# A change to a kernel

A Trainium2 kernel in raw Bass. Each change is traced through the code before it is run; then its result is given, and at the end why.

## The inputs

From the reference program:

~~~python
D_MODEL = 1024
BATCH = 1
SEQ = 512
DEPTH = 1
MIX_WIDTH = D_MODEL
SB_WIDTH = D_MODEL // 2
SB_HEADS = 8
SB_HEAD_DIM = SB_WIDTH // SB_HEADS
POOL_WIDTH = MIX_WIDTH - SB_WIDTH
POOL_WINDOWS = (2, 4, 8, 16)
POOL_GROUPS = len(POOL_WINDOWS)
POOL_GROUP_DIM = POOL_WIDTH // POOL_GROUPS
IN_WIDTH = 3 * SB_WIDTH + POOL_WIDTH
D_FF = -(-8 * D_MODEL // (3 * 256)) * 256
Q_BLOCK = 128
N_MOD = 6
EPS = 1e-6
CHUNK = 64
SSD_EXPAND = 2
SSD_INNER = SSD_EXPAND * D_MODEL
SSD_HEAD_DIM = 64
SSD_HEADS = SSD_INNER // SSD_HEAD_DIM
SSD_GROUPS = 4
SSD_HPG = SSD_HEADS // SSD_GROUPS
SSD_STATE = 128
SSD_CONV = 4
SSD_XBC = SSD_INNER + 2 * SSD_GROUPS * SSD_STATE
SCONV_DIM = D_MODEL
SCONV_K = 3
FFN_HIDDEN = ((8 * D_MODEL + 767) // 768) * 256
IN_SIZES = (SSD_INNER, SSD_XBC, SSD_HEADS, SCONV_DIM, SCONV_DIM, SCONV_DIM, D_MODEL, D_MODEL)
IN_DIM = sum(IN_SIZES)
IN_SPLITS = tuple(int(v) for v in np.cumsum(IN_SIZES)[:-1])
_drawn_inputs = setup_inputs
def setup_inputs(seed=0):
    out = dict(first_inputs(seed))
    for name, value in second_inputs(seed + 1).items():
        if name != "x":
            out[name + "_2"] = value
    return out
def setup_inputs(seed=0):
    import zlib
    import numpy as np
    out = dict(_drawn_inputs(seed))
    spreads = {}
    factors = {'b_cond': 2.863, 'ssd_conv_b_2': 8.0, 'ssd_norm_w_2': 2.842, 'norm_ffn_w_2': 2.799}
    for name, (base, spread) in spreads.items():
        noise = np.random.default_rng([zlib.crc32(name.encode()), seed]).standard_normal(out[name].shape)
        drawn = base * np.exp(spread * noise) if base else spread * noise
        out[name] = __import__('jax').numpy.asarray(drawn.astype(out[name].dtype))
    for name, factor in factors.items():
        out[name] = (out[name] * factor).astype(out[name].dtype)
    return out
~~~

## The kernel

This version passes the check below. Parts that the changes do not touch are left out, as marked.

~~~python
from contextlib import ExitStack
import concourse.bass as bass
from concourse import mybir
F32 = mybir.dt.float32
F32R = mybir.dt.float32r
ALU = mybir.AluOpType
ACT = mybir.ActivationFunctionType
P = 128
T = 512
D = 1024
KT = D // P
FT = 2816 // P
NCH = T // P
EPS = 1e-6
RING = 4
R0 = 4
LEAD = 3
# ... lines 18 to 23 left out
HALF = (slice(0, T // 2), slice(T // 2, T))
POOL_L = (5, 7)
# ... lines 26 to 36 left out
U_IN, U_OUT, U_GU1, U_DN1 = 0, 16, 24, 68
# ... lines 38 to 43 left out
def beside(kind, m):
    return [(part, m) for part in PARTS_OF[kind]]
# ... lines 46 to 63 left out
JOINTS = 4
# ... lines 65 to 67 left out
PIECES_OUT = [(m, slice(0, T)) for m in range(4)] + [(m, c) for c in HALF for m in range(4, KT)]
PIECES_DN = [(m, slice(0, T)) for m in range(KT - 1)] + [(KT - 1, c) for c in HALF]
N_OUT, N_DN = len(PIECES_OUT), len(PIECES_DN)
V_OUT = 1
V_DN1 = V_OUT + N_OUT + 1
# ... lines 73 to 90 left out
def hybrid_blocks(nc, w8, w22, wcond, wdt, wpool, vecs, cons, atts, sels, xin, out):
# ... lines 92 to 94 left out
    def sem(name):
        return ctx.enter_context(nc.semaphore(name))
    with ctx:
        con = sb("con", [P, NC])
        abc_a = sb("abc_a", [P, 2, T])
# ... lines 100 to 108 left out
        rr = sb("rr", [P, T])
# ... lines 110 to 116 left out
        gffn = sb("gffn", [P, KT])
# ... lines 118 to 142 left out
        def phase_f(a):
            with ExitStack() as s:
                t = dict(mix2=a("mix2", [P, KT, T], F32, s))
            t.update(h2h=a("h2h", [P, KT, T], F32R), h2l=a("h2l", [P, KT, T], F32R), fh1=a("fh1", [P, FT, T], F32R),
                     fl1=a("fl1", [P, FT, T], F32R), hth=a("hth", [P, RING, T // 2]))
# ... lines 148 to 153 left out
        mix2, h2h, h2l, fh1, fl1, hth, sqx, sg1, ff1, wdtr = region(phase_f)
# ... lines 155 to 195 left out
        (x_re, h3h, h3l, yh, vh, vl, cb, pr, cv, yl, yy, mh, ml, sga, ta, sgb, dt, dte, da, dta, ea, atok, toend, dec, cbm,
         btok, atg, xr, cx, th, xs, xdt, xde, seg, st, wdt2, twice, eab, yb, gz, abc_b) = region(phase_e)
        PR = ctx.enter_context(nc.psum_tensor("PR", [P, 4, T], F32))
        AX = ctx.enter_context(nc.psum_tensor("AX", [P, 4, T], F32))
        AXf = AX[:, :, :].rearrange("p a b -> p (a b)")
        raw_in = [sem(f"raw_in{j}") for j in range(RING)]
        cond_in = [sem(f"cond_in{j}") for j in range(RING)]
        s_vec, s_con, s_att, s_wp, s_wdt, s_out, out_ready = map(
            sem, ("s_vec", "s_con", "s_att", "s_wp", "s_wdt", "s_out", "out_ready"))
        s_x = [sem(f"s_x{e}") for e in range(2)]
        s_keep, s_back, wd_zero, dtt_ready, dtr_done = map(sem, ("s_keep", "s_back", "wd_zero", "dtt_ready", "dtr_done"))
        hi_ready, lo_ready, unit_used, cond_used = map(sem, ("hi_ready", "lo_ready", "unit_used", "cond_used"))
        cvec_ready, mod_ready, msum_done, shift_ready, bias_ready, scale_step = map(
            sem, ("cvec_ready", "mod_ready", "msum_done", "shift_ready", "bias_ready", "scale_step"))
        xa_scalar, xa_vector, xa_low, xa_full, h1_ready = map(sem, ("xa_scalar", "xa_vector", "xa_low", "xa_full", "h1_ready"))
        rows_taken, bias_done, q_whole = map(sem, ("rows_taken", "bias_done", "q_whole"))
# ... lines 212 to 217 stand in the diff
        qkl_ready = sem("qkl_ready")
        late_ready, z_done, az_ready, e_ready, l_ready, sp_ready, sph_ready, spl_ready = map(
            sem, ("late_ready", "z_done", "az_ready", "e_ready", "l_ready", "sp_ready", "sph_ready", "spl_ready"))
        mask_done, cum_done, w_ready, pv_done, mixh_ready, mixl_ready = map(
            sem, ("mask_done", "cum_done", "w_ready", "pv_done", "mixh_ready", "mixl_ready"))
        pad_zero, pstep, pooled_ready, pooly_done, poolh_ready, pooll_ready = map(
            sem, ("pad_zero", "pstep", "pooled_ready", "pooly_done", "poolh_ready", "pooll_ready"))
        gs_ready, us_ready = map(sem, ("gs_ready", "us_ready"))
        mix_ready, sg_ready, ff_ready, fh_ready, fl_ready = map(
            sem, ("mix_ready", "sg_ready", "ff_ready", "fh_ready", "fl_ready"))
        c_ready, pr_ready, cstep, cv_ready, vh_ready, vl_ready, sgb_ready, mrg_ready = map(
            sem, ("c_ready", "pr_ready", "cstep", "cv_ready", "vh_ready", "vl_ready", "sgb_ready", "mrg_ready"))
        xr_ready, tap, conv_ready, bc_ready, dt_done, dt_v, dt_a, acum_done, atok_ready = map(
            sem, ("xr_ready", "tap", "conv_ready", "bc_ready", "dt_done", "dt_v", "dt_a", "acum_done", "atok_ready"))
        cb_done, btr_done, rows_done, rows_ready, cbm_ready, btok_ready = map(
            sem, ("cb_done", "btr_done", "rows_done", "rows_ready", "cbm_ready", "btok_ready"))
        rows_kept = sem("rows_kept")
        abc_in = [sem(f"abc_in{j}") for j in range(2)]
        th_ready, xs_ready, xtr_done, xdt_ready, xde_ready, seg_ready, ex_ready, sc_ready = map(
            sem, ("th_ready", "xs_ready", "xtr_done", "xdt_ready", "xde_ready", "seg_ready", "ex_ready",
                  "sc_ready"))
        eab_ready, stp_done, st_step, y_done, yb_ready, yo_ready, y2_ready = map(
            sem, ("eab_ready", "stp_done", "st_step", "y_done", "yb_ready", "yo_ready", "y2_ready"))
        thz_ready, sz_ready, yv_ready, vsq_ready, yy_ready = map(
            sem, ("thz_ready", "sz_ready", "yv_ready", "vsq_ready", "yy_ready"))
        yh_ready, yl_ready, sga_ready, ta_ready, mh_ready, ml_ready = map(
            sem, ("yh_ready", "yl_ready", "sga_ready", "ta_ready", "mh_ready", "ml_ready"))
        block = ctx.enter_context(nc.Block())
        def con_(name, lo=0, n=P, rows=P):
            return con[0:rows, C[name] + lo:C[name] + lo + n]
        def vec_(name, k):
            return vec[:, bass.ds(k + V[name], 1)]
        def tile(t, k):
            return t[:, bass.ds(k, 1), :].rearrange("p a b -> p (a b)")
# ... lines 252 to 257 left out
        def bank(name):
# ... lines 259 to 261 left out
            return {2: PR[:, 2, :], 3: AX[:, 2, :], EARLY: PR[:, 3, :]}.get(u, PR[:, u % 2, :])
        def xa_high(k):
            return (xa_vector, (1, 3).index(k) + 1) if k in (1, 3) else (xa_scalar, (0, 2, 4, 5, 6, 7).index(k) + 1)
        def h_low(q, k):
            if k in POOL_L:
                return hl_pool, len(POOL_L) * q + POOL_L.index(k) + 1
            return hl_ready, KT + (KT - len(POOL_L)) * q + k + 1 - sum(b < k for b in POOL_L)
# ... lines 269 to 276 stand in the diff
            return ap.unsqueeze(len(ap.shape)).broadcast_to(shape)
        @block.sync
        def _(sp):
            def load_unit(u, j, src):
                if not isinstance(u, int) or u >= RING:
                    sp.wait_ge(lo_ready, u - (RING - 1))
                sp.dma_start(raw[:, j, 0:src.shape[-1]], src).then_inc(raw_in[j], 16)
            def load_cond(at, n=None):
                j = at % RING
                if at >= RING:
                    sp.wait_ge(cond_used, at - RING + 1)
                src = wcond[bass.ds(at if n is None else n, 1), :, :].rearrange("a p n -> (a p) n")
                sp.dma_start(cond[:, j, :], src).then_inc(cond_in[j], 16)
            def load_scale(e, i):
                at = RING * e + i
                j = at % RING
                if at >= RING:
                    sp.wait_ge(cond_used, at - RING + 1)
# ... lines 295 to 298 left out
            def stream(first, end, at=0):
                with sp.Fori(0, (end - first) // RING) as i:
                    for j in range(RING):
                        load_unit(RING * i + (first + j), j, w8_at(RING * i + (first + j - at)))
# ... lines 303 to 349 left out
            for n, (kind, m) in enumerate(MIXER):
# ... lines 351 to 359 left out
                first, step = W8_OF[kind]
# ... lines 361 to 377 left out
        def _(pool):
# ... lines 379 to 388 left out
            def h_lows(q, hh, hl):
                c = HALF[q % 2]
                for k in POOL_L:
                    pool.wait_ge(hh_ready, KT + KT * q + k + 1)
                    pool.tensor_tensor(hl[:, k, c], hth[:, k % RING, :], hh[:, k, c], ALU.subtract).then_inc(hl_pool, 1)
# ... lines 394 to 410 left out
        def _(pe):
# ... lines 412 to 423 left out
            def unit(u, j, oh, ol, k0, n, bank, first=True, last=True, each=None, order=None, late=False):
                pe.wait_ge(hi_ready, u + 1)
                for i, k in enumerate(order or range(n - late)):
                    if each is not None:
                        pe.wait_ge(*each(k))
                    w = slice(k * P, (k + 1) * P)
                    pe.matmul(bank, whi[:, j, w], oh[:, k0 + k, :], start=first and i == 0, stop=False)
                    pe.matmul(bank, whi[:, j, w], ol[:, k0 + k, :], start=False, stop=False)
                pe.wait_ge(lo_ready, u + 1)
                for i, k in enumerate(order or range(n - late)):
                    mm = pe.matmul(bank, wlo[:, j, k * P:(k + 1) * P], oh[:, k0 + k, :], start=False,
                                   stop=last and i == n - 1)
                if late:
                    pe.wait_ge(*each(n - 1))
                    mm = strip(j, oh, ol, k0, n - 1, bank, slice(0, T), False, last)
                mm.then_inc(unit_used, 1)
            def strip(j, oh, ol, k0, k, bank, c, start, stop):
                w = slice(k * P, (k + 1) * P)
                pe.matmul(bank[:, c], whi[:, j, w], oh[:, k0 + k, c], start=start, stop=False)
                pe.matmul(bank[:, c], whi[:, j, w], ol[:, k0 + k, c], start=False, stop=False)
                return pe.matmul(bank[:, c], wlo[:, j, w], oh[:, k0 + k, c], start=False, stop=stop)
            def with_high(j, oh, k, c):
                w = slice(k * P, (k + 1) * P)
                pe.matmul(PR[:, j, c], whi[:, j, w], oh[:, k, c], start=k == 0, stop=False)
                pe.matmul(PR[:, j, c], wlo[:, j, w], oh[:, k, c], start=False, stop=False)
            def with_low(j, ol, k, c):
                return pe.matmul(PR[:, j, c], whi[:, j, k * P:(k + 1) * P], ol[:, k, c], start=False, stop=k == KT - 1)
# ... lines 451 to 456 stand in the diff
                    mm = pe.matmul(AX[:, 3, HALF[q % 2]], con_("ones"), sqx[:, k, :], start=k == 0, stop=k == KT - 1)
                if k == KT - 1:
                    mm.then_inc(sqx_done, 1)
            def sumsq(ks):
                for k in ks:
                    pe.wait_ge(sq_ready, k + 1)
                    mm = pe.matmul(AX[:, 0, :], con_("ones"), mix1[:, k, :], start=k == 0, stop=k == KT - 1)
                mm.then_inc(sq_used, 1)
            def sum_once(n):
                pe.wait_ge(vacc, n)
                pe.matmul(AX[:, 0, :], con_("ones"), ssum[:, :], start=True, stop=True).then_inc(ss_ready, 1)
            def mod_sum(m):
                pe.wait_ge(cond_used, KT * m + KT)
                if m == 2:
                    pe.wait_ge(mod_ready, 3)
                for k in range(KT):
                    mm = pe.matmul(PR[:, 3, KT * m + k:KT * m + k + 1], macc[:, m % 2, k * P:(k + 1) * P],
                                   con_("ones", 0, 1), start=True, stop=True)
                mm.then_inc(msum_done, 1)
            def mod_part(m, ks, used):
                pe.wait_ge(cond_used, used)
                for k in ks:
                    mm = pe.matmul(PR[:, 3, KT * m + k:KT * m + k + 1], macc[:, m, k * P:(k + 1) * P], con_("ones", 0, 1),
# ... lines 480 to 681 left out
            for e, c in enumerate(HALF):
                for j in range(4):
# ... lines 684 to 693 left out
                    mm.then_inc(half_done if e == 0 else unit_used, 1)
            for e, c in enumerate(HALF):
                for k in range(KT):
                    pe.wait_ge(hh_ready, KT + KT * e + k + 1)
                    if e == 0 and k == 2:
                        mix_sum(1, V_OUT + N_OUT)
                    for j in range(3):
                        if e == 0 and k == 0:
                            pe.wait_ge(mix_ready, R0 + KT + j + 1)
                            pe.wait_ge(lo_ready, U_GU1 + j + 1)
                        with_high(j, h2h, k, c)
                    pe.wait_ge(*h_low(e, k))
                    for j in range(3):
                        mm = with_low(j, h2l, k, c)
                        if e == 1 and k == KT - 1:
                            mm.then_inc(unit_used, 1)
                    if e == 0 and k in SUMS_GU1:
                        x_sum(1, SUMS_GU1[k])
                if e == 0:
                    pe.wait_ge(mix_ready, R0 + N_OUT)
# ... lines 714 to 718 left out
                if e == 1:
                    mm.then_inc(unit_used, 1)
            def gate_up(first, first_u, hh, hl, ready, gate_taken, up_taken):
# ... lines 722 to 727 left out
                pe.wait_ge(gate_taken[0], R0 + FT - 1)
                pe.wait_ge(up_taken[0], R0 + FT - 1)
            def down(n, pairs, first_dn, fh, fl, down_taken):
                wait = banks([down_taken] * 2, nb=2)
                with pe.Fori(0, pairs) as i:
                    for b in range(2):
                        wait(i, b)
                        for j, (k0, nk) in enumerate(DOWN_K):
                            if b == 0:
                                pe.wait_ge(fl_ready, FT * (n - 1) + k0 + nk)
                            unit(8 * i + (first_dn + 4 * b + j), j, fh, fl, k0, nk, PR[:, b, :],
                                 first=j == 0, last=j == 3)
            gate_up(1, U_GU1, h2h, h2l, None, (sg_ready, R0), (ff_ready, R0))
            down(1, KT // 2 - 1, U_DN1, fh1, fl1, (mix_ready, R0 + N_OUT))
            pe.wait_ge(mix_ready, R0 + N_OUT + KT - 3)
            for j, (k0, nk) in enumerate(DOWN_K):
                unit(U_DN1 + 24 + j, j, fh1, fl1, k0, nk, PR[:, 0, :], first=j == 0, last=j == 3)
            pe.wait_ge(mix_ready, R0 + N_OUT + KT - 2)
            for e, c in enumerate(HALF):
                for j, (k0, nk) in enumerate(DOWN_K):
                    if e == 0:
                        pe.wait_ge(lo_ready, U_DN1 + 28 + j + 1)
# ... lines 750 to 762 stand in the diff
                    n = SUMS.index(name)
                    if n >= 4:
                        pe.wait_ge(*freed(SUMS[n - 4]))
                u = AT[name]
                unit(u, u % RING, h3h if oh is None else oh, h3l if ol is None else ol, k0, KT, bank(name),
                     first=kind != "A1", last=kind != "A0", each=each)
# ... lines 769 to 778 stand in the diff
                        pe.wait_ge(*h_low(2 + e, k))
# ... lines 780 to 795 stand in the diff
                for c in range(NCH):
                    mm = pe.matmul(AX[:, 0, 32 * c:32 * c + 32], sgb[0:64, 0, c * P:(c + 1) * P], twice[0:64, :],
                                   start=True, stop=True)
                mm.then_inc(dtr_done, 1)
            def dt_running():
                pe.wait_ge(dt_v, 6)
                for n, m in enumerate(("upto", "after", "ones")):
                    mm = pe.matmul(AX[:, 1, n * P:(n + 1) * P], con_(m), da[:, :, :].rearrange("p c h -> p (c h)"),
                                   start=True, stop=True)
                mm.then_inc(acum_done, 1)
                for c in range(NCH):
                    mm = pe.matmul(AX[0:32, 0, c * P:(c + 1) * P], da[:, c, :], con_("upto"), start=True, stop=True,
                                   skip_group_check=True)
                mm.then_inc(rows_done, 1)
            def group_start(g):
# ... lines 811 to 813 left out
                for c in range(NCH):
                    mm = pe.transpose(AX[:, 0, c * P:(c + 1) * P], bcm[:, g, c * P:(c + 1) * P], con_("ident"))
# ... lines 816 to 850 left out
            def group_sum(g):
                pe.wait_ge(vacc, V_SSD + 4 * (g + 1))
                pe.wait_ge(atok_ready, 3)
                pe.wait_ge(ln_ready, g + 9)
# ... lines 855 to 921 left out
            pe.wait_ge(res_ready, RES_WO + KT + KT - 3)
# ... lines 923 to 927 left out
            def last_sum(e):
                pe.wait_ge(msq_ready, MSQ_DN2 + KT + e)
                pe.matmul(AX[:, e, HALF[e]], con_("ones"), sq[:, 1, HALF[e]], start=False, stop=True).then_inc(ss_ready, 1)
            pe.wait_ge(res_ready, RES_WO + KT + KT - 2)
            for e, c in enumerate(HALF):
                for j, (k0, nk) in enumerate(DOWN_K):
# ... lines 934 to 941 left out
                    if e == 1:
                        mm.then_inc(unit_used, 1)
# ... lines 944 to 949 left out
        def _(act):
            def hi(i, per, c):
                j = c % RING
                if not isinstance(i, int) or per * i + c >= RING:
                    act.wait_ge(unit_used, per * i + (c - RING + 1))
                act.wait_ge(raw_in[j], (per // RING * 16) * i + 16 * (c // RING + 1))
                act.activation(whi[:, j, :], raw[:, j, :], ACT.Copy).then_inc(hi_ready, 1)
            def squares(ks):
                for k in ks:
                    act.activation(mix1[:, k, :], x[:, k, :], ACT.Square).then_inc(sq_ready, 1)
            def xa(k):
                act.wait_ge(ht_ready, k + 1)
                act.activation(mixh[:, k, :], xn[:, k, :], ACT.Copy, scale=amix[:, k:k + 1]).then_inc(xa_scalar, 1)
            def xa_whole(k):
                act.wait_ge(xa_low, k + 1)
                act.activation(xn[:, k, :], xn[:, k, :], ACT.Copy, scale=amix[:, k:k + 1]).then_inc(xa_full, 1)
            def rms(n, ready, count, width=D, bank=0, c=slice(0, T), dst=None):
                if dst is None:
                    act.preload_act_table_set("natural_log_exp_and_others")
                    dst = rr[:, :]
                act.wait_ge(ready, count)
                act.activation(dst, AX[:, bank, c], ACT.Ln, bias=vec_("eps", 0), scale=1.0 / width).then_inc(ln_ready, 1)
                act.wait_ge(ln_ready, n)
                act.activation(dst, dst, ACT.Exp, scale=-0.5).then_inc(r_ready, 1)
            def mix_rms(q):
# ... lines 975 to 980 stand in the diff
                        act.wait_ge(sqx_done, q)
                    act.wait_ge(res_ready, KT * q + k + 1)
                    act.activation(sqx[:, k, :], x[:, k, HALF[q % 2]], ACT.Square).then_inc(sqx_ready, 1)
            def split_half(q, hh, ks, shift=None):
                for k in ks:
                    act.wait_ge(ht_ready, KT + KT * q + k + 1)
                    h, dst = hth[:, k % RING, :], hh[:, k, HALF[q % 2]]
                    if shift is None:
                        ins = act.activation(dst, h, ACT.Copy)
                    elif k in POOL_L:
                        act.activation(h, h, ACT.Identity, bias=shift(k)).then_inc(hs_ready, 1)
                        act.wait_ge(hs_ready, len(POOL_L) * q + POOL_L.index(k) + 1)
                        ins = act.activation(dst, h, ACT.Copy)
                    else:
                        ins = act.activation(dst, h, ACT.Identity, bias=shift(k))
                    ins.then_inc(hh_ready, 1)
            def h1_high(k):
                act.wait_ge(xa_full, k + 1)
                act.activation(h1h[:, k, :], xn[:, k, :], ACT.Identity, bias=mod[:, k:k + 1]).then_inc(h1_ready, 1)
            for s in (mix_ready, sg_ready):
                act.sem_inc(s, R0)
            act.sem_inc(hh_ready, KT)
# ... lines 1003 to 1011 left out
            act.wait_ge(mod_ready, 1)
# ... lines 1013 to 1021 left out
            act.wait_ge(mod_ready, 2)
# ... lines 1023 to 1026 left out
            act.wait_ge(mod_ready, 3)
# ... lines 1028 to 1032 left out
            act.activation(kh[:, 0, :], PR[:, 1, :], ACT.Identity, bias=bias[:, 1:2]).then_inc(qkvu_ready, 1)
            h1_high(6)
            h1_high(7)
            def in_result(u):
                p, kind = int(QKVU[u][1]), "qkvu".index(QKVU[u][0])
                act.wait_ge(unit_used, u + 1)
# ... lines 1039 to 1061 left out
            def soft(h):
                for n, (c, w, _) in enumerate(PARTS):
                    k, cols = 2 * h + n + 1, slice(c, c + w)
# ... lines 1065 to 1122 left out
            def keep(slot, v, bank, dst, c):
                act.wait_ge(vacc, v)
                act.activation(sq[:, slot, 0:c.stop - c.start], bank[:, c], ACT.Square).then_inc(msq_ready, 1)
                act.activation(dst[:, c], bank[:, c], ACT.Copy).then_inc(mix_ready, 1)
            def out_piece(n):
                m, c = PIECES_OUT[n]
                act.wait_ge(*((half_done, n - 3) if 4 <= n < KT else (unit_used, U_OUT + m + 1)))
# ... lines 1130 to 1154 left out
            split_half(0, h2h, (4, 5, 6, 7), shift1)
            x_squares(1, range(KT))
            x_rms(1)
            split_half(1, h2h, range(KT), shift1)
            def feed_forward(n, first_u, sg, ff, fh):
                def pair(i, early=False):
                    for b in range(2):
                        hi(i, 4, first_u + 2 * b + LEAD + (early and b == 0))
                        if n == 1:
                            act.wait_ge(unit_used, 4 * i + (first_u + 2 * b + 1))
                            act.activation(sg[:, b, :], PR[:, 2 * b, :], ACT.Silu).then_inc(sg_ready, 1)
                        else:
                            act.wait_ge(gs_ready, 2 * i + (R0 + b + 1))
                            act.activation(sg[:, b, :], sg[:, b, :], ACT.Silu).then_inc(sg_ready, 1)
                        if not (early and b == 0):
                            hi(i, 4, first_u + 2 * b + 1 + LEAD)
                        act.wait_ge(ff_ready, 2 * i + (R0 + FT * (n - 1) + b + 1))
                        act.activation(tile(fh, 2 * i + b), ff[:, b, :], ACT.Copy).then_inc(fh_ready, 1)
                if n == 1:
                    pair(0, early=True)
                with act.Fori(1 if n == 1 else 0, FT // 2) as i:
                    pair(i)
            feed_forward(1, U_GU1, sg1, ff1, fh1)
            act.wait_ge(wd_zero, 1)
            act.wait_ge(s_wdt, 16)
# ... lines 1180 to 1215 stand in the diff
                    hi(0, 4, AT[name] + LEAD)
                act.wait_ge(unit_used, AT[name] + 1)
            def taken(name):
                n = CONVS.index(name)
                ahead(name)
                if n >= 2:
                    act.wait_ge(conv_ready, n - 1)
                act.activation(xr[:, n % 2, 3:], bank(name), ACT.Copy).then_inc(xr_ready, 1)
# ... lines 1224 to 1228 left out
            def part(name):
# ... lines 1230 to 1235 left out
                if kind == "c":
                    if m >= 2:
                        act.wait_ge(pr_ready, m - 1)
                    act.activation(cb[:, m % 2, :], bank(name), ACT.Copy).then_inc(c_ready, 1)
# ... lines 1240 to 1242 left out
                elif kind == "gb":
                    if m >= 2:
                        act.wait_ge(mrg_ready, m - 1)
                    act.activation(sgb[:, m % 2, :], bank(name), ACT.Sigmoid).then_inc(sgb_ready, 1)
            def v_square(s):
                act.wait_ge(yv_ready, s + 1)
                act.wait_ge(vacc, V_SSD - 1 + s)
                act.activation(sq[:, s % 2, :], yy[:, s, :], ACT.Square).then_inc(vsq_ready, 1)
# ... lines 1251 to 1260 left out
            act.wait_ge(ht_ready, H_WO)
            silu(("B", 0))
            act.activation(ea[:, :], vec[:, V["a_log"]:V["a_log"] + 32], ACT.Exp).then_inc(dt_a, 1)
            act.preload_act_table_set("natural_log_exp_and_others")
            act.wait_ge(dt_v, 4)
            act.activation(dte[:, :, :], dte[:, :, :], ACT.Exp).then_inc(dt_a, 1)
            act.wait_ge(dt_a, 3)
            act.activation(dte[:, :, :], dte[:, :, :], ACT.Ln, bias=1.0).then_inc(dt_a, 1)
# ... lines 1269 to 1367 left out
        def _(dve):
            counts = {"pool": 0}
            def cols(name, k=0, n=KT):
                return vec[:, V[name] + k:V[name] + k + n]
            def half_h(q, scale, shift, hh, hl, beside=lambda k: None):
                c = HALF[q % 2]
                dve.wait_ge(r_ready, 2 * q + 3)
                def full(k):
                    if k >= RING:
                        dve.wait_ge(*h_low(q, k - RING))
                    elif q >= 1:
                        dve.wait_ge(*h_low(q - 1, k + RING))
                    dve.scalar_tensor_tensor(hth[:, k % RING, :], x[:, k, c], scale(k), r_half(q), ALU.mult,
                                             ALU.mult).then_inc(ht_ready, 1)
                full(0)
                for k in range(KT):
                    if k + 1 < KT:
                        full(k + 1)
                    if k not in POOL_L:
                        dve.wait_ge(hh_ready, KT + KT * q + k + 1)
                        if shift is None:
                            ins = dve.tensor_tensor(hl[:, k, c], hth[:, k % RING, :], hh[:, k, c], ALU.subtract)
                        else:
                            ins = dve.scalar_tensor_tensor(hl[:, k, c], hth[:, k % RING, :], shift(k), hh[:, k, c],
                                                           ALU.add, ALU.subtract)
                        ins.then_inc(hl_ready, 1)
                    beside(k)
            def half_x(q, mix, gate, beside=lambda k: None):
                c = HALF[q % 2]
                dve.wait_ge(r_ready, 2 * q + 2)
                def residual(k):
                    dve.wait_ge(upd_ready, KT * q + k + 1)
                    dve.tensor_tensor(x[:, k, c], x[:, k, c], step_half(q, k), ALU.add).then_inc(res_ready, 1)
                for k in range(KT):
                    if k >= 2:
                        dve.wait_ge(res_ready, KT * q + k - 1)
                    dve.scalar_tensor_tensor(step_half(q, k), mix[:, k, c], gate[:, k:k + 1], r_half(q), ALU.mult,
                                             ALU.mult).then_inc(upd_ready, 1)
                    if k > 0:
                        residual(k - 1)
                    beside(k)
                residual(KT - 1)
# ... lines 1410 to 1421 left out
            def mod_scale(e, i):
                at, c = RING * e + i, slice(512 * e, 512 * e + 512)
# ... lines 1424 to 1436 left out
            def scale(e):
# ... lines 1438 to 1607 left out
            dve.tensor_tensor(mod[:, 16:48], PR[:, 3, 16:48], cols("b_cond", 16, 32), ALU.add).then_inc(mod_ready, 1)
            def accumulate(i, per, c, slot, first, v0):
                dve.wait_ge(msq_ready, per * i + (first + c + 1))
                dve.wait_ge(vacc, per * i + (v0 + c))
                dve.tensor_tensor(ssum[:, :], ssum[:, :], sq[:, slot, :], ALU.add).then_inc(vacc, 1)
            def add_piece(pieces, n, first, v0):
# ... lines 1614 to 1616 left out
                dve.tensor_tensor(ssum[:, c], ssum[:, c], sq[:, n % 2, 0:c.stop - c.start], ALU.add).then_inc(vacc, 1)
# ... lines 1618 to 1622 left out
            dve.wait_ge(mod_ready, 4)
            dve.tensor_tensor(gmix[:, :], mod[:, 16:24], cols("g_mix_post"), ALU.mult).then_inc(mod_ready, 1)
            dve.scalar_tensor_tensor(affn[:, :], mod[:, 32:40], 1.0, cols("g_ffn_pre"), ALU.add, ALU.mult).then_inc(
                mod_ready, 1)
            dve.tensor_tensor(gffn[:, :], mod[:, 40:48], cols("g_ffn_post"), ALU.mult).then_inc(mod_ready, 1)
            for n in range(4, KT):
                out_piece(n)
            dve.wait_ge(mod_ready, 7)
# ... lines 1631 to 1635 left out
            def feed_forward(n, first_u, sg, ff, fh, fl):
                done = FT * (n - 1)
                with dve.Fori(0, FT // 2) as i:
                    for b in range(2):
                        if n == 1:
                            dve.wait_ge(sg_ready, 2 * i + (R0 + done + b + 1))
                            dve.wait_ge(unit_used, 4 * i + (first_u + 2 * b + 2))
                            dve.tensor_tensor(ff[:, b, :], sg[:, b, :], PR[:, 2 * b + 1, :], ALU.mult).then_inc(ff_ready, 1)
                        else:
                            dve.wait_ge(unit_used, 4 * i + (first_u + 2 * b + 1))
                            dve.wait_ge(ff_ready, 2 * i + (R0 + done + b - 1))
                            dve.wait_ge(fl_ready, 2 * i + (done + b - 1))
                            dve.tensor_tensor(sg[:, b, :], PR[:, 2 * b, :], rr[:, :], ALU.mult).then_inc(gs_ready, 1)
                            dve.wait_ge(unit_used, 4 * i + (first_u + 2 * b + 2))
                            dve.tensor_tensor(ff[:, b, :], PR[:, 2 * b + 1, :], rr[:, :], ALU.mult).then_inc(us_ready, 1)
                            dve.wait_ge(sg_ready, 2 * i + (R0 + done + b + 1))
                            dve.wait_ge(us_ready, 2 * i + (R0 + b + 1))
                            dve.tensor_tensor(ff[:, b, :], ff[:, b, :], sg[:, b, :], ALU.mult).then_inc(ff_ready, 1)
                        dve.wait_ge(fh_ready, 2 * i + (done + b + 1))
                        dve.tensor_tensor(tile(fl, 2 * i + b), ff[:, b, :], tile(fh, 2 * i + b), ALU.subtract).then_inc(
                            fl_ready, 1)
            feed_forward(1, U_GU1, sg1, ff1, fh1, fl1)
            dve.wait_ge(unit_used, U_DN1)
            dve.memset(wdt2[:, 64 * KT:].bitcast(F32), 0.0).then_inc(wd_zero, 1)
            for e in range(2):
                dve.tensor_copy(twice[32 * e:32 * e + 32, :], con[32 * e:32 * e + 32, C["ident"] + 32 * e:C["ident"] + 32 * e + 32]
                                ).then_inc(wd_zero, 1)
            dve.wait_ge(dt_a, 1)
# ... lines 1664 to 1682 stand in the diff
            dve.wait_ge(pad_zero, 5)
            def conv4(name):
                kind, m = name
                n = CONVS.index(name)
                chan = {"xs": m, "B": 16 + m, "C": 20 + m}[kind]
                dve.wait_ge(xr_ready, n + 1)
                if n >= 2 and CONVS[n - 2][0] != "xs":
                    dve.wait_ge(bc_ready, sum(c[0] != "xs" for c in CONVS[:n - 1]))
                dve.tensor_scalar(cx[:, n % 2, :], xr[:, n % 2, 0:T], vec_("conv_w", chan), vec_("conv_b", chan), ALU.mult,
                                  ALU.add).then_inc(tap, 1)
                for k in (1, 2, 3):
                    dve.wait_ge(tap, 3 * n + k)
                    dve.scalar_tensor_tensor(cx[:, n % 2, :], xr[:, n % 2, k:k + T], vec_("conv_w", chan + 24 * k),
                                             cx[:, n % 2, :], ALU.mult, ALU.add).then_inc(tap if k < 3 else conv_ready, 1)
            def part(name):
# ... lines 1698 to 1701 left out
                elif kind == "x":
                    dve.wait_ge(c_ready, m + 1)
                    dve.wait_ge(unit_used, AT[name] + 1)
                    dve.tensor_tensor(pr[:, q, 2:], cb[:, q, :], bank(name), ALU.mult).then_inc(pr_ready, 1)
                    dve.wait_ge(pr_ready, m + 1)
                    dve.tensor_scalar(cv[:, q, :], pr[:, q, 0:T], vec_("sconv_w", m), None, ALU.mult).then_inc(cstep, 1)
                    for k in (1, 2):
                        dve.wait_ge(cstep, 3 * m + k)
                        dve.scalar_tensor_tensor(cv[:, q, :], pr[:, q, k:k + T], vec_("sconv_w", m + 8 * k), cv[:, q, :],
                                                 ALU.mult, ALU.add).then_inc(cstep, 1)
                elif kind == "b":
                    dve.wait_ge(cstep, 3 * m + 3)
                    dve.wait_ge(unit_used, AT[name] + 1)
                    dve.tensor_tensor(cv[:, q, :], cv[:, q, :], bank(name), ALU.mult).then_inc(cv_ready, 1)
                    dve.wait_ge(vh_ready, m + 1)
                    dve.tensor_tensor(vl[:, m, :], cv[:, q, :], vh[:, m, :], ALU.subtract).then_inc(vl_ready, 1)
                elif kind == "pj":
                    dve.wait_ge(sgb_ready, m + 1)
                    dve.wait_ge(unit_used, AT[name] + 1)
                    dve.tensor_tensor(bcm[:, MRG_AT[m], :], sgb[:, q, :], bank(name), ALU.mult).then_inc(mrg_ready, 1)
            conv4(("B", 0))
            dve.wait_ge(dtr_done, 1)
            dve.tensor_tensor(dta[:, :, :], AX[:, 0, 0:P].rearrange("p (c h) -> p c h", c=NCH),
                              cols("dt_bias", 0, 32).unsqueeze(1).broadcast_to([P, NCH, 32]), ALU.add).then_inc(dt_v, 1)
# ... lines 1726 to 1728 left out
            dve.scalar_tensor_tensor(dte[:, :, :], dte[:, :, :], -2.0, dta[:, :, :], ALU.mult, ALU.add).then_inc(dt_v, 1)
            conv4(("C", 0))
            dve.wait_ge(dt_a, 4)
            dve.scalar_tensor_tensor(dt[:, :, :], dta[:, :, :], 0.0, dte[:, :, :], ALU.max, ALU.add).then_inc(dt_v, 1)
# ... lines 1733 to 1736 left out
            dve.tensor_scalar(halves[:, 0:16], cols("ssd_norm_w_2", 0, 16), 0.5, None, ALU.mult).then_inc(dt_v, 1)
            dve.tensor_scalar(halves[:, 16:32], cols("d_skip", 0, 16), 0.5, None, ALU.mult).then_inc(dt_v, 1)
# ... lines 1739 to 1878 left out
def kernel(**inputs):
# ... lines 1880 to 1909 left out
    cols = [column(a["c"]), column(a["b_cond"]), column(a["g_mix_pre"]), column(a["g_mix_post"]), column(a["g_ffn_pre"]),
# ... lines 1911 to 1935 left out
~~~

## The check

Each version is built for the chip and then run in the instruction-level simulator with its race detector on. The run must end, and the outputs must be finite and agree with the reference within bounds. A version can fail by a data race, a semaphore race, a deadlock, NaN or inf, wrong values, a read of memory that it has not written, or a refusal by the build. The simulator fills memory that was never written with NaN and refuses most reads of bytes that still belong to an earlier tile. The race detector takes semaphore waits and drains, with what follows from them, as order. Queue order serves between TensorE's matmuls and transposes, except in the row-tile case below; on another engine it does not order a compute instruction's write after an earlier compute instruction's read, whatever the distance. It also counts as data races, when nothing orders them, two engines on one PSUM bank and 32-partition quadrant, reads included; two matmuls from different row tiles of one tiling mode into one bank and quadrant; and two Pool instructions in which different Q7 cores both read or both write the same 16 partitions, the cores being counted from each operand's start partition. A wait on an engine's compute instruction covers its earlier compute instructions. Most reads of SBUF or PSUM bytes last written under another tensor's name are refused, padding included.

## Change 1, to the kernel above

~~~diff
--- before.py
+++ after.py
@@ -212,6 +212,8 @@
         sq_ready, sq_used, ss_ready, ln_ready, r_ready = map(sem, ("sq_ready", "sq_used", "ss_ready", "ln_ready", "r_ready"))
         msq_ready, vacc = map(sem, ("msq_ready", "vacc"))
         half_done, sqx_ready, sqx_done = map(sem, ("half_done", "sqx_ready", "sqx_done"))
+        gsq_ready, cross_ready, cross_acc, gsq_acc, three_done, u_step, u_ready = map(
+            sem, ("gsq_ready", "cross_ready", "cross_acc", "gsq_acc", "three_done", "u_step", "u_ready"))
         ht_ready, hs_ready, hh_ready, hl_ready, hl_pool, upd_ready, res_ready = map(
             sem, ("ht_ready", "hs_ready", "hh_ready", "hl_ready", "hl_pool", "upd_ready", "res_ready"))
         qkvu_ready, vtr_done, vtok_ready = map(sem, ("qkvu_ready", "vtr_done", "vtok_ready"))
@@ -269,8 +271,17 @@
         def r_half(q):
             return AX[:, (2, 0)[q % 2], HALF[q % 2]]
         def step_half(q, k):
-            bank = PR[:, 3, :] if q == JOINTS - 1 else AX[:, 1, :]
-            return bank[:, HALF[k % 2]]
+            return AX[:, 1, HALF[k % 2]] if q < 2 else AX[:, 3, HALF[0]]
+        cross_sum, gsq_sum = abc_a[:, 0, :], abc_a[:, 1, :]
+        def gsq(n, c):
+            return sqx[:, 2 * (n % 2):2 * (n % 2) + 2, :].rearrange("p a b -> p (a b)")[:, 0:c.stop - c.start]
+        def cross(c):
+            return sqx[:, 4:6, :].rearrange("p a b -> p (a b)")[:, 0:c.stop - c.start]
+        def whole_sum(q):
+            return sqx[:, 4 + q, :]
+        def gate_sums(q):
+            bank = AX[:, 1, :] if q == 2 else PR[:, 3, :]
+            return bank[:, HALF[0]], bank[:, HALF[1]]
         def abc(s):
             return (abc_a, abc_b)[s % 2]
         def spread(ap, shape):
@@ -451,6 +462,12 @@
             def mix_sum(q, v):
                 pe.wait_ge(vacc, v)
                 pe.matmul(AX[:, 0, HALF[q % 2]], con_("ones"), ssum[:, HALF[q % 2]], start=True, stop=True).then_inc(ss_ready, 1)
+            def gate_sum(q, n):
+                c, (at_cross, at_gsq) = HALF[q % 2], gate_sums(q)
+                pe.wait_ge(cross_acc, n + 1)
+                pe.matmul(at_cross, con_("ones"), cross_sum[:, c], start=True, stop=True)
+                pe.wait_ge(gsq_acc, n + 2)
+                pe.matmul(at_gsq, con_("ones"), gsq_sum[:, c], start=True, stop=True).then_inc(three_done, 1)
             def x_sum(q, ks=range(KT)):
                 for k in ks:
                     pe.wait_ge(sqx_ready, KT * q + k + 1)
@@ -750,13 +767,13 @@
                     for k in range(nk):
                         if e == 1 and j == 0 and k == 4:
                             mix_sum(2, V_DN1 + N_DN - 1)
+                        if e == 1 and j == 1 and k == 2:
+                            gate_sum(2, N_DN - 1)
                         mm = strip(j, fh1, fl1, k0, k, PR[:, 1 + e, :], c, j == 0 and k == 0, j == 3 and k == nk - 1)
                     if e == 1:
                         mm.then_inc(unit_used, 1)
                 if e == 0:
                     mm.then_inc(half_done, 1)
-            x_sum(2)
-            mix_sum(3, V_DN1 + N_DN)
             def mixed(name, oh=None, ol=None, k0=0, each=None):
                 kind, m = name
                 if kind != "A1":
@@ -769,10 +786,14 @@
             def first_units():
                 pe.wait_ge(dt_v, 1)
                 for e, c in enumerate(HALF):
+                    own = range(4 if e == 1 else 3)
                     for k in range(KT):
+                        if e == 0 and k == 5:
+                            mix_sum(3, V_DN1 + N_DN)
+                            gate_sum(3, N_DN)
                         pe.wait_ge(hh_ready, KT + KT * (2 + e) + k + 1)
                         pe.matmul(AX[:, 1, c], wdt2[:, 64 * k:64 * k + P], h3h[:, k, c], start=k == 0, stop=False)
-                        for j in range(3):
+                        for j in own:
                             if e == 0 and k == 0:
                                 pe.wait_ge(lo_ready, U_SC + j + 1)
                             with_high(j, h3h, k, c)
@@ -780,16 +801,15 @@
                         mm = pe.matmul(AX[:, 1, c], wdt2[:, 64 * k:64 * k + P], h3l[:, k, c], start=False, stop=k == KT - 1)
                         if e == 1 and k == KT - 1:
                             mm.then_inc(dt_done, 1)
-                        for j in range(3):
+                        for j in own:
                             mm = with_low(j, h3l, k, c)
                             if e == 1 and k == KT - 1:
                                 mm.then_inc(unit_used, 1)
                     if e == 0:
-                        x_sum(3)
                         pe.wait_ge(lo_ready, U_SC + 4)
-                    for k in range(KT):
-                        mm = strip(3, h3h, h3l, 0, k, PR[:, 3, :], c, k == 0, k == KT - 1)
-                mm.then_inc(unit_used, 1)
+                        pe.wait_ge(u_ready, 2)
+                        for k in range(KT):
+                            strip(3, h3h, h3l, 0, k, PR[:, 3, :], c, k == 0, k == KT - 1)
             def dt_turn():
                 pe.wait_ge(dtt_ready, 1)
                 pe.wait_ge(wd_zero, 3)
@@ -975,6 +995,18 @@
                 rms(2 * q + 2, ss_ready, q + 1, c=HALF[q % 2], dst=r_half(q))
             def x_rms(q):
                 rms(2 * q + 3, sqx_done, q + 1, bank=3, c=HALF[q % 2], dst=r_half(q))
+            def gate_rms(q):
+                c, n = HALF[q % 2], 2 * q + 2
+                act.wait_ge(ss_ready, q + 1)
+                act.activation(AX[:, 0, c], AX[:, 0, c], ACT.Ln, bias=vec_("eps", 0), scale=1.0 / D).then_inc(ln_ready, 1)
+                act.wait_ge(ln_ready, n)
+                act.activation(rr[:, c], AX[:, 0, c], ACT.Exp, scale=-0.5).then_inc(r_ready, 1)
+            def whole_rms(q):
+                n = 2 * q + 3
+                act.wait_ge(u_ready, q - 1)
+                act.activation(r_half(q), whole_sum(q), ACT.Ln, bias=vec_("eps", 0), scale=1.0 / D).then_inc(ln_ready, 1)
+                act.wait_ge(ln_ready, n)
+                act.activation(r_half(q), r_half(q), ACT.Exp, scale=-0.5).then_inc(r_ready, 1)
             def x_squares(q, ks):
                 for k in ks:
                     if k == 0 and q >= 1:
@@ -1180,36 +1212,38 @@
             wdt_high = wdt2[:, 0:64 * KT].rearrange("p (k n) -> p k n", k=KT)[:, :, 0:32]
             act.activation(wdt_high, wdtr[:, :, :], ACT.Copy).then_inc(dt_a, 1)
             act.preload_act_table_set("natural_log_exp_and_others")
+            act.wait_ge(mod_ready, 7)
             def down_piece(n):
                 m, c = PIECES_DN[n]
                 act.wait_ge(*((half_done, 5) if n == KT - 1 else (unit_used, U_DN1 + 4 * m + 4)))
-                keep(n % 2, V_DN1 + n - 1, PR[:, (0, 1, 2)[n - 6], :], mix2[:, m, :], c)
-            with act.Fori(0, KT // 2 - 1) as i:
-                for b in range(2):
-                    for j in range(4):
-                        hi(i, 8, U_DN1 + 4 * b + j + LEAD)
-                    act.wait_ge(unit_used, 8 * i + (U_DN1 + 4 * b + 4))
-                    keep(b, 2 * i + (V_DN1 + b - 1), PR[:, b, :], tile(mix2, 2 * i + b), slice(0, T))
+                keep(n % 2, V_DN1 + n - 1, PR[:, m % 2 if n < 7 else n - 6, :], mix2[:, m, :], c)
+                act.wait_ge(mix_ready, R0 + N_OUT + n + 1)
+                act.wait_ge(gsq_acc, n + 1)
+                act.activation(gsq(n, c), mix2[:, m, c], ACT.Square, scale=gffn[:, m:m + 1]).then_inc(gsq_ready, 1)
+            for n in range(6):
+                for j in range(4):
+                    hi(0, 4, U_DN1 + 4 * n + j + LEAD)
+                down_piece(n)
             for j in range(4):
                 hi(0, 4, U_DN1 + 24 + j + LEAD)
             down_piece(6)
             hi(0, 4, U_DN1 + 28 + LEAD)
             down_piece(7)
-            mix_rms(2)
+            gate_rms(2)
             hi(0, 4, U_SC)
-            x_squares(2, (0, 1))
+            whole_rms(2)
             hi(0, 4, U_SC + 1)
-            x_squares(2, (2, 3, 4))
+            split_half(2, h3h, (0,))
             hi(0, 4, U_SC + 2)
-            x_squares(2, (5, 6, 7))
+            split_half(2, h3h, (1,))
             down_piece(8)
-            x_rms(2)
-            mix_rms(3)
-            split_half(2, h3h, (0, 1, 2))
+            split_half(2, h3h, (2, 3))
             hi(0, 4, U_SC + 3)
-            split_half(2, h3h, range(3, KT))
-            x_squares(3, range(KT))
-            x_rms(3)
+            split_half(2, h3h, (4, 5))
+            gate_rms(3)
+            split_half(2, h3h, (6,))
+            whole_rms(3)
+            split_half(2, h3h, (7,))
             split_half(3, h3h, range(KT))
             def ahead(name):
                 if AT[name] >= U_SC + 4:
@@ -1664,19 +1698,69 @@
             wdt_parts = wdt2[:, 0:64 * KT].rearrange("p (k n) -> p k n", k=KT)
             dve.tensor_tensor(wdt_parts[:, :, 32:64], wdtr[:, :, :], wdt_parts[:, :, 0:32], ALU.subtract).then_inc(dt_v, 1)
             def down_piece(n):
+                m, c = PIECES_DN[n]
                 add_piece(PIECES_DN, n, N_OUT, V_DN1)
+                dve.wait_ge(mix_ready, R0 + N_OUT + n + 1)
+                dve.wait_ge(cross_acc, n + 1)
+                dve.scalar_tensor_tensor(cross(c), mix2[:, m, c], gffn[:, m:m + 1], x[:, m, c], ALU.mult,
+                                         ALU.mult).then_inc(cross_ready, 1)
+                dve.wait_ge(cross_ready, n + 1)
+                dve.tensor_tensor(cross_sum[:, c], cross_sum[:, c], cross(c), ALU.add).then_inc(cross_acc, 1)
+                dve.wait_ge(gsq_ready, n + 1)
+                dve.wait_ge(gsq_acc, n + 2)
+                dve.tensor_tensor(gsq_sum[:, c], gsq_sum[:, c], gsq(n, c), ALU.add).then_inc(gsq_acc, 1)
+            def whole(q):
+                c, u, (at_cross, at_gsq), at = HALF[q % 2], whole_sum(q), gate_sums(q), 4 * (q - 2)
+                dve.wait_ge(r_ready, 2 * q + 2)
+                dve.wait_ge(three_done, q - 1)
+                dve.tensor_tensor(u, at_gsq, rr[:, c], ALU.mult).then_inc(u_step, 1)
+                dve.wait_ge(u_step, at + 1)
+                dve.scalar_tensor_tensor(u, at_cross, 2.0, u, ALU.mult, ALU.add).then_inc(u_step, 1)
+                dve.wait_ge(u_step, at + 2)
+                dve.tensor_tensor(u, u, rr[:, c], ALU.mult).then_inc(u_step, 1)
+                dve.wait_ge(u_step, at + 3)
+                dve.tensor_tensor(u, u, AX[:, 3, c], ALU.add).then_inc(u_step, 1)
+                dve.wait_ge(u_step, at + 4)
+                dve.tensor_scalar(u, u, 0.0, None, ALU.max).then_inc(u_ready, 1)
+            def half_both(q, beside=lambda k: None):
+                c = HALF[q % 2]
+                def step(k):
+                    if k >= 1:
+                        dve.wait_ge(res_ready, KT * q + k)
+                    dve.scalar_tensor_tensor(step_half(q, k), mix2[:, k, c], gffn[:, k:k + 1], rr[:, c], ALU.mult,
+                                             ALU.mult).then_inc(upd_ready, 1)
+                def residual(k):
+                    dve.wait_ge(upd_ready, KT * q + k + 1)
+                    dve.tensor_tensor(x[:, k, c], x[:, k, c], step_half(q, k), ALU.add).then_inc(res_ready, 1)
+                def full(k):
+                    dve.wait_ge(*(h_low(q, k - RING) if k >= RING else h_low(q - 1, k + RING)))
+                    dve.wait_ge(res_ready, KT * q + k + 1)
+                    dve.scalar_tensor_tensor(hth[:, k % RING, :], x[:, k, c], cols("norm_mix_w_2", k, 1), r_half(q), ALU.mult,
+                                             ALU.mult).then_inc(ht_ready, 1)
+                for k in range(2):
+                    step(k)
+                    residual(k)
+                dve.wait_ge(r_ready, 2 * q + 3)
+                full(0)
+                for k in range(KT):
+                    if k + 2 < KT:
+                        step(k + 2)
+                    if k + 1 < KT:
+                        full(k + 1)
+                    if k + 2 < KT:
+                        residual(k + 2)
+                    if k not in POOL_L:
+                        dve.wait_ge(hh_ready, KT + KT * q + k + 1)
+                        dve.tensor_tensor(h3l[:, k, c], hth[:, k % RING, :], h3h[:, k, c], ALU.subtract).then_inc(hl_ready, 1)
+                    beside(k)
             dve.memset(ssum[:, :], 0.0).then_inc(vacc, 1)
-            with dve.Fori(0, KT // 2 - 1) as i:
-                for b in range(2):
-                    accumulate(i, 2, b, b, N_OUT, V_DN1)
-            down_piece(6)
-            down_piece(7)
-            h_2 = (lambda k: cols("norm_mix_w_2", k, 1), None, h3h, h3l)
-            half_x(2, mix2, gffn)
-            down_piece(8)
-            half_h(2, *h_2)
-            half_x(3, mix2, gffn)
-            half_h(3, *h_2)
+            dve.memset(cross_sum, 0.0).then_inc(cross_acc, 1)
+            dve.memset(gsq_sum, 0.0).then_inc(gsq_acc, 2)
+            for n in range(8):
+                down_piece(n)
+            whole(2)
+            half_both(2, lambda k: down_piece(8) if k == 3 else whole(3) if k == 5 else None)
+            half_both(3)
             dve.memset(pr[:, :, 0:2], 0.0).then_inc(pad_zero, 1)
             dve.wait_ge(dt_done, 1)
             dve.memset(xr[:, :, 0:3], 0.0).then_inc(pad_zero, 1)
~~~

### Trace

1. The hunks in the diff's order.
- Seven semaphores are added: `gsq_ready`, `cross_ready`, `cross_acc`, `gsq_acc`, `three_done`, `u_step`, `u_ready`.
- `step_half` for q ≥ 2 becomes `AX[:, 3, HALF[0]]`. New views are placed on `abc_a` (two running sums) and on `sqx` (slots 0-3 gsq, 4-5 cross, 6 and 7 whole sums). `gate_sums` uses AX bank 1 for q=2 and PR bank 3 for q=3.
- PE: `gate_sum` is added; `gate_sum(2)` is put in the down tail; `x_sum(2)`, `x_sum(3)` and the old place of `mix_sum(3)` go. `mix_sum(3)` and `gate_sum(3)` enter `first_units` at e=0, k=5. Unit 3 joins the interleave for e=1.
- ACT: `gate_rms` and `whole_rms` are added, the down loop is unrolled, and `down_piece(8)` now stands after `split_half(2, h3h, (0,))` and `(1,)`.
- DVE: new sums per piece, `whole`, and `half_both`.

2. Do the piece counters agree? `cross_acc` is 1 after the memset and `gsq_acc` is 2. ACT piece 0 waits for `gsq_acc` 1, piece 1 for 2, and piece 2 for 3, which is piece 0's add. Piece 8 waits for 9, which is 2+7, so piece 6's add has freed slot 0. PE `gate_sum(2, 8)` waits for `cross_acc` 9 = 1+8 and `gsq_acc` 10 = 2+8; `gate_sum(3, 9)` waits for 10 and 11. For `keep`, `vacc` V_DN1+n-1 is the add of piece n-2. These all match.

3. Do the rms counters agree? ACT order is `gate_rms(2)`, `whole_rms(2)`, `gate_rms(3)`, `whole_rms(3)`, giving `ln_ready` and `r_ready` 6, 7, 8, 9. DVE waits for 2q+2 in `whole` and 2q+3 in `half_both`: 6, 7, 8, 9. `group_sum` still finds `ln_ready` g+9 with 9 as its base. `u_step` waits are 1 to 4 for q=2 and 5 to 8 for q=3.

4. Is the sum of squares in AX bank 3 still there? `x_sum(0)` and `x_sum(1)` wrote HALF[0] and HALF[1], and `x_rms` only read them. `whole(2)` reads HALF[0] before `half_both(2)` overwrites it with steps. `whole(3)` reads HALF[1], which no step touches. The algebra, x² + 2·r·cross + r²·gsq, takes x before its update; `down_piece(8)` reads `x[:, 7, HALF[1]]`, which `half_both(2)` leaves alone.

5. Is the single step slot guarded? step(2) waits for `res_ready` 16+2, residual(1)'s increment; step(7) waits for 16+7. For q=3, step(0) has no wait of its own, but full(7) of q=2 waited for `res_ready` 24. That settles the slot. Each new DVE instruction has at most one PSUM tensor: `at_gsq` with `rr`, `at_cross` with `u`, `AX[:, 3, c]` with `u`, x with `step_half`, and x with `r_half`.

6. Can `half_both(2)` deadlock? At k=2 DVE waits for hh of k=2, which needs ACT's `down_piece(8)`; that needs `unit_used` U_DN1+32, `vacc` V_DN1+7 and `gsq_acc` 9, all given by PE's tail and DVE's pieces up to 6 or 7. At k=3 DVE adds piece 8. PE at k=5 has passed low part 4, which DVE makes at k=4; its `mix_sum(3)` and `gate_sum(3)` then run. ACT's `gate_rms(3)` follows splits 4 and 5, and DVE's `whole(3)` at k=5 has already issued full(6). `whole_rms(3)` then gets `u_ready` 2. No cycle appears in the printed lines. Pool's order is left out.

7. Are AX banks 0 and 1 and PR bank 3 ordered? PE's `mix_sum(3)` at k=5 follows the wait for hh of k=4, after `gate_rms(2)` on ACT. AX bank 1 is written by the wdt matmul after hh of k=0, which descends from `whole(2)` through `u_ready`, `r_ready` and `ht_ready`. PR bank 3 is read by `whole(3)`, and PE waits for `u_ready` 2 before `strip(3, ...)`. The start flags clear bits only over finished groups, which the Trainium skill's PSUM page allows since data stays.

8. Are PR banks 0, 1 and 2 free when `first_units` begins? The down tail writes `PR[:, 1 + e, :]`, so e=1 fills PR bank 2, HALF[1]. ACT reads it in `down_piece(8)`: `PR[:, m % 2 if n < 7 else n - 6, :]` with n=8 gives bank 2, read by both Square and Copy in `keep`. Pieces 6 and 7, in banks 0 and 1, precede every split of q=2, so hh covers those two.

9. What orders bank 2? PE at e=0, k=0 runs `pe.wait_ge(hh_ready, KT + KT * 2 + 0 + 1)`, which is 25. The count is 8 from the `sem_inc`, 8 from q=0 and 8 from q=1, so 25 comes from `split_half(2, h3h, (0,))`. On ACT that stands before `hi(0, 4, U_SC + 1)`, `split_half(2, h3h, (1,))`, `hi(0, 4, U_SC + 2)` and `down_piece(8)`. Then, for j=2, PE waits for `lo_ready` U_SC+3 and calls `with_high(2, h3h, 0, HALF[0])`, writing `PR[:, 2, 0:256]` with start.

10. Does `lo_ready` U_SC+3 cover piece 8? It needs the high part of unit U_SC+2, made by `hi(0, 4, U_SC + 2)`, again before `down_piece(8)`. That `hi` waits for `unit_used` U_SC-1, met when PE ends j=2 of the tail. Piece 8 itself waits for U_DN1+32, the end of j=3, right where PE turns to `first_units`. `dt_v` 1 is from DVE before the pieces. No `mix_ready` or `vacc` wait for piece 8 stands between; the first is `mix_sum(3)` at k=5. The call site of `first_units` and Pool's loop are left out; the printed body holds no such wait.

11. Does the half difference help? PE writes columns 0-255 and ACT reads 256-511 of one bank, on all four quadrants. The Trainium skill's PSUM page makes disjoint columns in one bank × quadrant a collision all the same. In the old order every split of q=2 stood after `down_piece(8)`, so hh of k=0 carried this order; moving two splits ahead removed it.

12. Remaining places. The `sqx` slots are disjoint: 0-3, 4-5, 6, 7. `abc_a` is zeroed by memset before the adds; its earlier and later users are partly left out. `mod_ready` 7 covers `gffn` for ACT.

13. Weighing: the forecast is a data race on PR bank 2 between PE's first matmul of unit U_SC+2 and ACT's reads for `down_piece(8)`. No printed wait orders them on any schedule, and both become ready at nearly the same time. What remains uncertain is a hidden wait at the call site or in Pool's order.

Verdict before the run: it fails with a data race (chance of passing: 12 in 100).

### Result

The version failed with a data race.

~~~text
PsumBankConflict: PSUM bank conflict (core 0): PE WRITE(PR) and the earlier Activation READ(PR) both use PSUM bank 2, partitions 0-31, and nothing orders them: the earlier instruction is Activation instruction #391 and engine PE is only synchronized with Activation instructions through #388.
Prior Instruction I-8157 : ACT Activation out=[dt.float32@mix2_set+3840:[[4096, 128], [1, 256]]] in=[dt.float32@PR_set+1280:[[2048, 128], [1, 256]], 0, 1, 0] func=ActivationFunctionType.Copy  update:S[mix_ready]++1
Current Instruction I-2981 :  PE Matmult wait:S[lo_ready]>=103 out=[dt.float32@PR_set+1024:[[2048, 128], [1, 256]]] in=[dt.float32r@h3h_set:[[4096, 128], [1, 256]], dt.float32r@whi_set+2048:[[4096, 128], [1, 128]]] start_tensor_calc=True stop_tensor_calc=False tile_size=(128, 128) tile_position=(0, 0) 
~~~

## Trying a fix

Steps 8 to 11 found this fault: Activation #391 is the Copy of `down_piece(8)` from PR bank 2, and PE is synchronized only through #388. The repair has PE wait for piece 8's `mix_ready` just before `j == 2`, which keeps both early splits and leaves banks 0 and 1 free.

~~~diff
--- before.py
+++ after.py
@@ -797,4 +797,6 @@
                             if e == 0 and k == 0:
                                 pe.wait_ge(lo_ready, U_SC + j + 1)
+                                if j == 2:
+                                    pe.wait_ge(mix_ready, R0 + N_OUT + N_DN)
                             with_high(j, h3h, k, c)
                         pe.wait_ge(*h_low(2 + e, k))
~~~

Piece 8's Copy raises `mix_ready` to R0 + N_OUT + 9, and its Square stands earlier on ACT, so one wait covers both reads of bank 2. Piece 8 needs only the finished down tail, earlier sums and two splits, none of which needs a later PE matmul, so no deadlock shows. The remaining risk is a second fault, likely in left-out users of `abc_a` or in Pool's order, hidden by this early stop. Chance of passing: 80 in 100.

The patched version passed the check.

The run confirms that a wait for piece 8's `mix_ready` orders the bank 2 write and that no deadlock follows; the patched version was not run on a chip. This cures the fault: the wait covers Square and Copy. It gives up any overlap of piece 8's Square and Copy in `keep` with unit U_SC+2's first matmul and the PE work queued behind it. The forecast's risks in `abc_a` and Pool's order were guesses at left-out lines, marked as likely.

## Why change 1 failed

The deciding rule is in the Trainium skill's PSUM page: two engines on one bank × quadrant at once collide, even in disjoint columns. Before the change all of `split_half(2, ...)` followed `down_piece(8)` on ACT, so the first `hh_ready` wait in `first_units` carried the order. On a chip an overlap raises an error and can corrupt the read. How often they would overlap is not run.

The trace in hindsight. The forecast was right. Steps 8, 10 and 11 hold, and so does the conclusion of step 9, but one detail of step 9 is false: `split_half(2, h3h, (0,))` stands after `hi(0, 4, U_SC + 1)` on ACT, not before it. It still stands before `hi(0, 4, U_SC + 2)`, `split_half(2, h3h, (1,))` and `down_piece(8)`, so the missing order is the same. The result settles the doubt of steps 10 and 13: no wait hidden at the call site of `first_units` or in Pool's order covers the Copy. Steps 6, 10, 12 and 13 rested partly on left-out lines. The patched version keeps the unrolled loop, the early splits and the interleaving, and it ran to its end, so no deadlock appeared there, as step 6 expected.

To carry over. When an evacuation of a PSUM bank is moved behind instructions whose semaphore used to imply it, list the next accesses to that bank × quadrant, reads by another engine included, and check that a wait on each access or earlier on its engine still covers the evacuation, disjoint columns included.
